# A change to a kernel

A Trainium2 kernel in raw Bass. Each change is traced through the code before it is run; then its result is given, and at the end why.

## The inputs

From the reference program:

~~~python
D_MODEL = 1024
BATCH = 1
SEQ = 1024
DEPTH = 1
DEC_BATCH = 1
DEC_SEQ = 64
PAST_LEN = 512
CHUNK = 64
CONV_W = 4
D_RNN = 1024
RG_BLOCKS = 8
RG_BW = D_RNN // RG_BLOCKS
RG_C = 8.0
D_ML = 2 * D_MODEL
H_ML = 8
DH_IN = D_ML // H_ML
DK = 128
DV = 256
D_FF = 4 * D_MODEL
EPS = 1e-6
IN_SIZES = (D_RNN, D_RNN, D_ML, D_ML, H_ML, H_ML, D_MODEL, D_MODEL)
D_IN_TOTAL = 2 * D_RNN + 2 * D_ML + 2 * H_ML + 2 * D_MODEL
kernel_name = 'hawk_mlstm_parallel_streaming_step'
~~~

The reference program's inputs, by name, type and shape:

~~~text
x_prompt: float32 [1, 1024, 1024]
x_sample: float32 [1, 64, 1024]
state_rglru_conv: float32 [1, 1, 3, 1024]
state_rglru_h: float32 [1, 1, 1024]
state_mlstm_conv: float32 [1, 1, 3, 2048]
state_mlstm_C: float32 [1, 1, 8, 256, 128]
state_mlstm_n: float32 [1, 1, 8, 128]
state_mlstm_m: float32 [1, 1, 8]
norm_mix: float32 [1, 1024]
w_in: float32 [1, 1024, 8208]
b_if: float32 [1, 16]
conv_rglru_w: float32 [1, 4, 1024]
conv_rglru_b: float32 [1, 1024]
rglru_wa: float32 [1, 8, 128, 128]
rglru_ba: float32 [1, 1024]
rglru_wx: float32 [1, 8, 128, 128]
rglru_bx: float32 [1, 1024]
rglru_lambda: float32 [1, 1024]
conv_mlstm_w: float32 [1, 4, 2048]
conv_mlstm_b: float32 [1, 2048]
mlstm_wq: float32 [1, 8, 256, 128]
mlstm_wk: float32 [1, 8, 256, 128]
mlstm_wv: float32 [1, 8, 256, 256]
w_branch_a: float32 [1, 1024, 1024]
w_branch_b: float32 [1, 2048, 1024]
w_out: float32 [1, 1024, 1024]
norm_mlp: float32 [1, 1024]
w_mlp_up: float32 [1, 1024, 4096]
w_mlp_down: float32 [1, 4096, 1024]
norm_final: float32 [1024]
~~~

## The kernel

This version passes the check below. Parts that the changes do not touch are left out, as marked.

~~~python
from contextlib import ExitStack
import numpy as np
import concourse.bass as bass
from concourse import mybir
F32 = mybir.dt.float32
F32R = mybir.dt.float32r
ACT = mybir.ActivationFunctionType
ALU = mybir.AluOpType
P = 128
D_MODEL = 1024
SEQ = 1024
DEC_SEQ = 64
CONV_W = 4
TAIL = CONV_W - 1
HEADS = 8
DK = 128
DV = 256
# ... lines 18 to 22 left out
KB = D_MODEL // P
# ... lines 24 to 27 left out
TILES = 3
TW = COLS // TILES
BANK = 512
CH = 128
NCH = SEQ // CH + 1
KEY0 = [CH * c for c in range(NCH - 1)] + [COLS - CH]
COL0 = [CH * c for c in range(NCH - 1)] + [SAMPLE0]
VW = DV + 1
VALUE_AT = [(c // 2, c % 2) for c in range(7)] + [(4, 0), (4, 1)]
CLEN = [CH] * (NCH - 1) + [DEC_SEQ]
CHUNK = 512
# ... lines 39 to 46 left out
W_HEAD = W_Z0 + 4
PER_HEAD = 10
# ... lines 49 to 60 left out
B_UNITS = 4 * B_GROUPS
# ... lines 62 to 72 left out
A_HD, B_HD = A_X0 + 2, B_X0 + 2
# ... lines 74 to 76 left out
MC = SEQ + DEC_SEQ
LAST_TILES = [(576, MC), (236, 576), (0, 236)]
LAST_W = max(hi - lo for lo, hi in LAST_TILES)
POOL_BLOCKS = (4, 0, 0)
# ... lines 81 to 84 left out
HT = HALF // 2
# ... lines 86 to 92 left out
ALL_GROUPS = UP_GROUPS + DOWN_GROUPS
# ... lines 94 to 136 left out
XC, R, I, TH, G, SQ, H, GG = range(8)
# ... lines 138 to 143 left out
GAP_COLS = slice(SEQ, SAMPLE0)
HB = COLS // 2
HBT = ((0, 274), (274, HB))
B_FIRST, B_SECOND = slice(0, HB), slice(HB, COLS)
# ... lines 148 to 157 left out
def build(nc, x_t, small_d, rowmask_d, w_d, c0_d, rows_d, mixa_d, y_d, conv_d, hlast_d, c_d, n_d, m_d):
    outer = ExitStack()
    sb_in = lambda st, name, shape, dt=F32: st.enter_context(nc.sbuf_tensor(name, shape, dt))
    sb = lambda name, shape, dt=F32: sb_in(outer, name, shape, dt)
    sem = lambda name: outer.enter_context(nc.semaphore(name))
    ps = outer.enter_context(nc.psum_tensor("ps", [P, 8, BANK], F32))
    slot_a, slot_b = ps[:, 0:3, 0:TW], ps[:, 3:6, 0:TW]
# ... lines 165 to 170 left out
    with ExitStack() as st:
        last_x = sb_in(st, "last_x", [P, KB, 2, MC], F32R)
# ... lines 173 to 176 left out
    sb("u_space", [P, 2 * KB * COLS])
    acc = sb("acc", [P, KB, COLS])
    w_raw = sb("w_raw", [P, 2, CHUNK])
# ... lines 180 to 186 stand in the diff
        b_hi4 = sb_in(st, "b_hi4", [P, CHUNK], F32R)
        b_lo4 = sb_in(st, "b_lo4", [P, CHUNK], F32R)
    rstd2 = sb("rstd2", [P, COLS])
    rstd = rstd2[:, 0:COLS]
    cso = sb("cso", [P, 24, 6])
    hso = sb("hso", [P, KB, 2])
    nso = sb("nso", [P, HEADS, 2])
    mso = sb("mso", [HEADS, 2])
    less = sb("less", [P, KB])
    with ExitStack() as st:
        p0 = sb_in(st, "p0", [P, 4, COLS])
# ... lines 198 to 217 left out
    with ExitStack() as st:
        xm_hi = sb_in(st, "xm_hi", [P, 2, COLS], F32R)
        xm_lo = sb_in(st, "xm_lo", [P, 2, COLS], F32R)
        xc_hi = sb_in(st, "xc_hi", [P, 2, COLS], F32R)
        xc_lo = sb_in(st, "xc_lo", [P, 2, COLS], F32R)
        preq = sb_in(st, "preq", [P, COLS + TAIL])
        vt = sb_in(st, "vt", [P, NCH * VW])
        bc = sb_in(st, "bc", [P, 3, COLS])
        cst = sb_in(st, "cst", [P, 2, VW])
        csm = sb_in(st, "csm", [P, VW])
        kt = sb_in(st, "kt", [P, 2, P])
        sw = sb_in(st, "sw", [P, 2, P])
        zw = sb_in(st, "zw", [P, 2, P])
        bp = sb_in(st, "bp", [P, 2, 8])
        ecol = sb_in(st, "ecol", [P, 2, NCH, HEADS])
# ... lines 233 to 238 stand in the diff
        b_rows = sb_in(st, "b_rows", [P, ROW_BUFS, COLS])
        b_hi3 = sb_in(st, "b_hi3", [P, CHUNK], F32R)
# ... lines 241 to 247 left out
        b_raw21 = sb_in(st, "b_raw21", [P, CHUNK])
# ... lines 249 to 256 left out
    with ExitStack() as st:
        act_hi = sb_in(st, "act_hi", [P, KB, COLS], F32R)
        act_lo = sb_in(st, "act_lo", [P, KB, COLS], F32R)
        tmp = sb_in(st, "tmp", [P, 4, COLS])
# ... lines 261 to 285 left out
    sq = tmp[:, 0, 0:2 * LAST_W].rearrange("p (a c) -> p a c", a=2)
# ... lines 287 to 300 left out
    res_s = [tmp[:, 1, 0:HALF]] * 3 + [stage[:, 0, 0:HALF]]
    last_t3 = stage[:, 2, 0:HALF]
    squares = [tmp[:, 2, 0:MC]] * (KB - 1) + [stage[:, 1, 0:MC]]
# ... lines 304 to 312 left out
    b_pairs = [ps[:].rearrange("p a b -> p (a b)")[:, 1024 * j + 238:1024 * j + 238 + HB] for j in range(4)]
    b_snap4 = small[:, 0:HB]
    y_quarters = z_rows.rearrange("p a (b c) -> p (a b) c", b=2)
    kz = bc[:, 2, :]
    vt3 = vt[:].rearrange("p (c v) -> p c v", v=VW)
# ... lines 318 to 325 left out
    s_va, s_k_mm, s_r_mm = sem("v_first_mm"), sem("k_mm"), sem("r_mm")
    s_out = sem("stored")
    s_const, s_const_dve = sem("constants_set"), sem("dve_constants_set")
# ... lines 329 to 333 left out
    (r_tap0, r_xhi, r_sq, r_th, r_tg, r_a, r_gain, r_yhi) = [sem("rg_" + n) for n in (
        "tap0", "x_hi", "sq", "th", "tg", "a", "gain", "y_hi")]
# ... lines 336 to 344 left out
    (m_xhi, m_tap0, m_sig, m_chi, m_e, m_kt, m_zs) = [sem("ml_" + n) for n in (
        "x_hi", "tap0", "sig", "c_hi", "e", "kt", "zs")]
    (m_bp, m_pad, m_xlo, m_conv, m_silu, m_clo, m_hcol, m_mask, m_qw, m_sw, m_c, m_rec, m_hn, m_y,
     m_cs, m_no) = [sem("ml_" + n) for n in (
# ... lines 349 to 359 stand in the diff
    g_gb, g_u = sem("early_gb_in"), sem("early_gb_scaled")
    b_acc = sem("branch_b_added")
# ... lines 362 to 365 left out
    r_raw11, r_raw12, r_raw21 = [sem("mlp_raw" + n) for n in ("11", "12", "21")]
# ... lines 367 to 374 left out
    f_mm, f_prod, f_acc, f_gain = [sem("final_" + n) for n in ("mm", "product", "added", "gain")]
# ... lines 376 to 379 left out
    x2_d = nc.dram_tensor("residual", (KB, P, MC), F32, kind="Internal").ap()
    forms_d = nc.dram_tensor("hid_forms", (DOWN_GROUPS * KEPT, P, 4, HALF), F32, kind="Internal").ap()
    late_d = nc.dram_tensor("late_forms", (18, P, HALF), F32, kind="Internal").ap()
    hid_d = nc.dram_tensor("hid", (KB, P, MC), F32, kind="Internal").ap()
    block = outer.enter_context(nc.Block())
    def as3(ap):
        return ap.rearrange("p (a b) -> p a b", a=TILES)
# ... lines 387 to 454 left out
    def last_rows(eng, piece):
        lo, hi = LAST_TILES[-1]
        js = slice(KB // LAST_PIECES * piece, KB // LAST_PIECES * (piece + 1))
        eng.wait_ge(f_yv, TILES + piece)
# ... lines 459 to 486 left out
    def _(sp):
# ... lines 488 to 542 left out
        def b_raw(dst, t, part, inc):
            group, r = divmod(t, 4)
            for first, end in ((0, 3), (3, 4)):
                at = D_HEAD + D_PER_HEAD * (4 * group + first) + (6 if 4 * group + first == LAST_HEAD else 10) + r
                src = w_d[at:at + D_PER_HEAD * (end - first - 1) + 1:D_PER_HEAD, :, part * P:(part + 1) * P]
                sp.dma_start(dst[:, first * P:end * P].rearrange("p (a m) -> p a m", m=P),
                             src.rearrange("a p m -> p a m")).then_inc(inc, 16)
# ... lines 550 to 554 left out
        def gb_fetch(first, end):
            for c in range(first, end):
                fetch(W_GB + c, c % 2, D_GB + (2 + c if c < 2 * GBS - 4 else 2 * KB - 4 + (0, 2, 1, 3)[c - 2 * GBS + 4]))
        gb_fetch(0, 3)
        sp.wait_ge(s_chunk, W_GB)
        sp.wait_ge(y_st, 32 * 4)
        sp.wait_ge(t_st, 16 * 4)
        b_load(B11)
        b_load(T1)
        b_raw(b_raw21[:], 0, 2, r_raw21)
        gb_fetch(3, 8)
        sp.wait_ge(m_y, 2 * HEADS)
        sp.wait_ge(m_o_mm, NCH * HEADS)
        b_load(T2)
        gb_fetch(8, 10)
        sp.wait_ge(t_st, 16 * HEADS)
# ... lines 571 to 577 stand in the diff
        sp.wait_ge(s_chunk, W_GB + 12)
        b_load(B21)
        b_load(T3)
        sp.wait_ge(s_wlo, W_GB + 14)
        b_raw(raw12, 0, 1, r_raw12)
        b_raw(b_raw22[1][:], 1, 3, r_raw22[1])
# ... lines 584 to 586 left out
        for t in range(1, B_UNITS + 1):
            if t < B_UNITS:
                if t > 1:
                    sp.wait_ge(v_lo, b_index(t - 2, P4) + 1)
                    b_raw(b_raw22[t % 2][:], t, 3, r_raw22[t % 2])
                sp.wait_ge(w_add, 4 * t - 1)
                b_raw(raw11, t, 0, r_raw11)
                sp.wait_ge(v_lo, b_index(t - 1, P7) + 1)
                b_raw(b_raw21[:], t, 2, r_raw21)
                sp.wait_ge(w_add, 4 * t)
                b_raw(raw12, t, 1, r_raw12)
# ... lines 598 to 688 left out
        def row(n):
# ... lines 690 to 695 left out
            sp.dma_start(stage[:, n % 2, 0:MC], x2_d[n]).then_inc(g_in[n % 2], 16)
# ... lines 697 to 728 left out
        for t, (lo, hi) in enumerate(LAST_TILES[:-1]):
            parts = [(f_yv, slice(POOL_BLOCKS[t], KB))] + ([(f_yp, slice(0, POOL_BLOCKS[t]))] if t == 0 else [])
            for done, js in parts:
                sp.wait_ge(done, t + 1)
                for c0, c1, at in ((lo, min(hi, SEQ), lo), (SEQ, hi, SAMPLE0)):
                    if c0 < c1:
                        sp.dma_start(y_d[js, :, at:at + c1 - c0].rearrange("j p c -> p j c"), acc[:, js, c0:c1])\
                            .then_inc(s_out, 16)
        for piece in (0, 2):
            last_rows(sp, piece)
        sp.wait_ge(s_out, 16 * (4 + TILES + 2 + LAST_PIECES))
# ... lines 740 to 746 stand in the diff
        def split(c, j, first, free=None):
            pool.wait_ge(s_raw[c], 16 * j + 16)
            if free is not None:
# ... lines 750 to 754 left out
            nc.gpsimd.tensor_tensor(w_lo[:, c, :], w_raw[:, c, :], w_hi[:, c, :].bitcast(F32),
                                    ALU.subtract).then_inc(s_wlo, 1)
# ... lines 757 to 759 left out
        nc.gpsimd.tensor_tensor(third_lo[:], third_raw[:], third_hi[:].bitcast(F32), ALU.subtract).then_inc(s_wlo, 1)
        pool.wait_ge(s_whi, 4)
        nc.gpsimd.tensor_tensor(fourth_lo[:], fourth_raw[:], fourth_hi[:].bitcast(F32), ALU.subtract).then_inc(s_wlo, 1)
# ... lines 763 to 765 left out
        split(1, 2, True)
        def both(i):
# ... lines 768 to 773 stand in the diff
                         (t_sums[:, 3, :], b21, t_sums[:, 1, :]))[n]
            if n == 0:
# ... lines 776 to 788 stand in the diff
            split(1, j + 3, False)
            y_sum(h, 2)
# ... lines 791 to 797 left out
        def b_weight_lo(q, src):
            s = b_weights(q)
            pool.wait_ge(v_hi, q + 1)
            nc.gpsimd.tensor_tensor(b_los[s], src, b_his[s].bitcast(F32), ALU.subtract).then_inc(v_lo, 1)
        def b_combine(out, x, y, op):
            nc.gpsimd.tensor_tensor(out, x, y, op).then_inc(w_add, 1)
        def b_sum1(t):
            pool.wait_ge(r_raw21, 32 * t + 32)
            pool.wait_ge(r_raw22[t % 2], 32 * (t // 2) + 32)
            b_combine(b_sum[:], b_raw21[:], b_raw22[t % 2][:], ALU.add)
        def b_sum3(t):
            pool.wait_ge(r_raw11, 32 * t + 32)
            pool.wait_ge(w_add, 4 * t + 1)
            b_combine(b_raw21[:], raw11, b_raw21[:], ALU.subtract)
        def b_sum2(t):
            pool.wait_ge(v_lo, b_index(t, P5) + 1)
            b_combine(b_sum[:], b_sum[:], raw11, ALU.subtract)
        def b_sum4(t):
            pool.wait_ge(r_raw12, 32 * t + 32)
            pool.wait_ge(v_lo, b_index(t, P6) + 1)
            b_combine(b_sum[:], raw12, b_sum[:], ALU.subtract)
# ... lines 819 to 827 left out
        for t in range(B_UNITS):
            final = t == B_UNITS - 1
            b_sum4(t)
            b_weight_lo(b_index(t, P7), b_raw21[:])
            if not final:
# ... lines 833 to 847 left out
        def lo(group, r, product, src):
            q, s = index(group, r, product), slot_of(group, r, product)
            pool.wait_ge(v_hi, q + 1 + B_PRODUCTS)
            nc.gpsimd.tensor_tensor(w_los[s], src, w_his[s].bitcast(F32), ALU.subtract).then_inc(v_lo, 1)
        def combine(out, a, b, op):
            nc.gpsimd.tensor_tensor(out, a, b, op).then_inc(w_add, 1)
        def sum1(group, r):
            u = 4 * group + r
            pool.wait_ge(r_raw21, 16 * u + 16 + B_RAWS)
# ... lines 857 to 869 left out
        def unit(group, r, final=False):
# ... lines 871 to 901 left out
        nc.gpsimd.tensor_tensor(w_los[0], raw11, w_his[0].bitcast(F32), ALU.subtract).then_inc(v_lo, 1)
# ... lines 903 to 921 left out
        for c in range(2 * KB):
            hi_c, lo_c = down_weights(c)
            pool.wait_ge(s_whi, W_MLP + c + 1)
            nc.gpsimd.tensor_tensor(lo_c, last_raws[c % 4], hi_c.bitcast(F32), ALU.subtract).then_inc(s_wlo, 1)
        for t, (lo, hi) in enumerate(LAST_TILES[:1]):
# ... lines 927 to 931 left out
    def _(pe):
        def weight_block(slot, k, last_k, chunk, ws, off, last, rhs_hi, rhs_lo, before=None, done=None, parts=None):
            if chunk is not None:
                pe.wait_ge(s_wlo, chunk + 1)
            if before is not None:
                before(k)
            hi, lo = (w[:, off:off + P] for w in parts or (w_hi[:, ws, :], w_lo[:, ws, :]))
            terms = list(enumerate(((hi, rhs_hi), (hi, rhs_lo), (lo, rhs_hi))))
            order = [(n, t) for n in range(3) for t in range(TILES)]
            for n, t in order:
                w, r = terms[n][1]
                mm = nc.tensor.matmul(slots[slot][:, t, :], w, r(k)[:, t * TW:(t + 1) * TW],
                                      start=(k == 0 and n == 0), stop=(k == last_k and n == 2))
            if last:
                mm.then_inc(s_chunk, 1)
            elif k == last_k and done is not None:
                mm.then_inc(done, 1)
        def product(slot, blocks, rhs_hi, rhs_lo, before=None, done=None):
            for k, (chunk, ws, off, last) in enumerate(blocks):
# ... lines 951 to 953 left out
        def full_odd(chunk):
            return [(c, 1 - ws, off, last) for c, ws, off, last in full(chunk)]
# ... lines 956 to 962 stand in the diff
            for c in range(NCH):
                mm = nc.tensor.matmul(ps[:, 6, c:c + 1], p0[:, 2, KEY0[c]:KEY0[c] + CH], ones[:, 0:1],
                                      start=True, stop=True)
            mm.then_inc(s_norm, 1)
        def broadcast(t):
# ... lines 968 to 974 stand in the diff
            pe.wait_ge(s_nhi, 1)
            pe.wait_ge(s_wlo, 1)
            for n, (w, x) in enumerate(((hi, u_hi), (lo, u_hi), (hi, u_lo))):
                if n == 2:
                    pe.wait_ge(s_nlo, 1)
                for t in range(TILES):
                    nc.tensor.matmul(slots[RG_SLOT[0][XR]][:, t, :], w, x[:, 0, t * TW:(t + 1) * TW],
                                     start=n == 0, stop=False)
        def first_xr(k):
            pe.wait_ge(s_nlo, k + 1)
            weight_block(RG_SLOT[0][XR], k, KB - 1, 2 if k == 4 else None, 0, (k % 4) * P, k % 4 == 3,
                         *U, parts=(third_hi, third_lo) if k >= 4 else None)
        def first_gr(k):
            weight_block(RG_SLOT[0][GR], k, KB - 1, (1, 3)[k // 4] if k % 4 == 0 else None, 1, (k % 4) * P, k % 4 == 3,
                         *U, parts=(fourth_hi, fourth_lo) if k >= 4 else None)
        def first_pair():
# ... lines 991 to 1000 left out
            for t in range(TILES):
                broadcast(t)
        def rg(i, first=False):
            for half in range(2):
# ... lines 1005 to 1016 left out
                if start:
                    pe.wait_ge(n_out, TILES)
# ... lines 1019 to 1038 left out
        def pair_of(chunk, a, b, out=None):
            pe.wait_ge(s_drA, a)
            product(0, full(chunk), *U)
            pe.wait_ge(s_drB, b)
            if out is not None:
                pe.wait_ge(m_oe, out)
            product(1, full(chunk + 2), *U)
# ... lines 1046 to 1048 left out
        for r, row in enumerate((EE, MASK)):
            for c in range(NCH):
                o = (r * NCH + c) * HEADS
                mm = nc.tensor.transpose(ps[:, 6, o:o + HEADS], acc[0:HEADS, row, KEY0[c]:KEY0[c] + CH],
                                         small[0:HEADS, S_ID:S_ID + HEADS])
        mm.then_inc(w_tr, 1)
        pair_of(W_Z0, A_X0 + 1, B_X0 + 1)
        def head(h, final=False):
            c0, a0, b0 = W_HEAD + PER_HEAD * h, A_HD + 4 * h, B_HD + 4 * h
            C = (lambda k: xc_hi[:, k, :], lambda k: xc_lo[:, k, :])
            pe.wait_ge(s_drA, a0)
            product(0, [(c0, 0, 0, False), (None, 0, P, False)], *C,
                    before=lambda k: pe.wait_ge(m_clo, 2 * h + k + 1), done=s_k_mm)
            pe.wait_ge(s_drB, b0)
            product(1, [(None, 0, 2 * P, False), (None, 0, 3 * P, True)], *C)
            pe.wait_ge(s_wlo, c0 + 2)
            pe.wait_ge(s_drA, a0 + 1)
            def scores(c):
                if c == 0:
                    pe.wait_ge(w_colz, 1)
                    pe.wait_ge(s_drB, b0 + 1)
                elif c == 1:
                    pe.wait_ge(s_drA, a0 + 2)
                k0, t0, n = KEY0[c], COL0[c], CLEN[c]
                nc.tensor.matmul(ps[:, 6 + c % 2, 0:n], kz[:, k0:k0 + CH], preq[:, t0:t0 + n], start=True, stop=True)
                nc.tensor.transpose(ps[:, 5 - 3 * (c % 2), 0:P], kz[:, k0:k0 + CH],
                                    small[:, S_ID:S_ID + P]).then_inc(m_s_mm, 1)
            for c in range(NCH):
# ... lines 1077 to 1079 left out
                out = ps[:, b, half * DV:(half + 1) * DV]
                k0 = KEY0[c]
                for cb in range(2):
                    wv_hi, wv_lo = (w[:, 1, cb * DV:(cb + 1) * DV] for w in (w_hi, w_lo))
                    x_hi, x_lo = (x[:, cb, k0:k0 + CH] for x in (xm_hi, xm_lo))
                    for n, (l, r) in enumerate(((x_hi, wv_hi), (x_hi, wv_lo), (x_lo, wv_hi))):
                        mm = nc.tensor.matmul(out, l, r, start=(cb == 0 and n == 0), stop=(cb == 1 and n == 2))
                if c in (5, 6):
                    mm.then_inc(s_va, 1)
            mm.then_inc(s_chunk, 1)
# ... lines 1090 to 1092 left out
            for c in range(NCH):
                t0, n = COL0[c], CLEN[c]
# ... lines 1095 to 1097 left out
                nc.tensor.matmul(ps[:, c % 2, 0:VW], kt[:, c % 2, :], vt3[:, c, :],
# ... lines 1099 to 1102 left out
                else:
                    if c == 1:
                        pe.wait_ge(s_drB, b0 + 2)
                    if c < NCH - 1:
                        pe.wait_ge(m_c, NCH * h + c)
# ... lines 1108 to 1138 stand in the diff
            if c < 2:
                pe.wait_ge(s_dr[i % 2], (A_GB, B_GB)[i % 2] + i // 2)
# ... lines 1141 to 1143 left out
        def b_multiply(q, f, group):
            s, out = b_weights(q), b_pairs[b_slot(q)]
            pe.wait_ge(v_lo, q + 1)
            for k in range(4):
# ... lines 1148 to 1150 left out
                for n, (l, x) in enumerate(((w_h, b_form[f][0]), (w_h, b_form[f][1]), (w_l, b_form[f][0]))):
                    for lo, hi in HBT:
                        mm = nc.tensor.matmul(out[:, lo:hi], l, x[:, k, lo:hi],
                                              start=(k == 0 and n == 0), stop=(k == 3 and n == 2))
            mm.then_inc(s_mm, 1)
        b_multiply(0, B11, 0)
        pe.wait_ge(s_drA, A_WO)
        for t in range(B_UNITS):
            group, final = t // 4, t == B_UNITS - 1
# ... lines 1160 to 1176 left out
            if not final:
# ... lines 1178 to 1183 left out
        for k in range(KB):
            for half in range(2):
# ... lines 1186 to 1190 left out
                weight_block(half, k, KB - 1, W_OUT + c if k % 4 == 0 else None, half, (k % 4) * P, k % 4 == 3, *A,
                             before=lambda k: pe.wait_ge(s_nlo, KB + k + 1), parts=(out_his[c], out_los[c]))
# ... lines 1193 to 1196 left out
        def multiply(group, r, product, ready):
            s, f, out = slot_of(group, r, product), OPERAND[product], bank(group, r, product)
            pe.wait_ge(v_lo, index(group, r, product) + 1 + B_PRODUCTS)
            for k in range(4):
                if ready is not None:
# ... lines 1202 to 1204 left out
                for n, (l, x) in enumerate(((w_h, form[f][0]), (w_h, form[f][1]), (w_l, form[f][0]))):
                    for t in range(2):
                        mm = nc.tensor.matmul(out[:, t, :], l, x[:, k, t * HT:(t + 1) * HT],
                                              start=(k == 0 and n == 0), stop=(k == 3 and n == 2))
            mm.then_inc(s_mm, 1)
        def mean_square(group, r):
# ... lines 1211 to 1221 stand in the diff
            start = isinstance(group, int) and group == 0
            if not (start and r == 0):
# ... lines 1224 to 1237 left out
            if not final:
# ... lines 1239 to 1257 left out
        def group_of(group, first, following_first=None, final=False):
            for r in range(4):
                unit(group, r, first if r == 0 else None, following_first if r == 3 else None,
                     final=final and r == 3)
        pe.wait_ge(s_drA, A_ML)
        pe.wait_ge(v_lo, 1 + B_PRODUCTS)
        for k in range(4):
            pe.wait_ge(s_nlo, LO_AT[0, B11, k])
            w_h, w_l = (w[:, k * P:(k + 1) * P] for w in (w_his[0], w_los[0]))
            for n, (l, x) in enumerate(((w_h, form[B11][0]), (w_h, form[B11][1]), (w_l, form[B11][0]))):
                for t in range(2):
                    mm = nc.tensor.matmul(pairs[0][:, t, :], l, x[:, k, t * HT:(t + 1) * HT],
                                          start=(k == 0 and n == 0), stop=(k == 3 and n == 2))
        mm.then_inc(s_mm, 1)
# ... lines 1272 to 1276 left out
        for group in range(UP_GROUPS, ALL_GROUPS):
            v = group - UP_GROUPS + 1
            group_of(group, by_pair(v), by_pair(v + 1), final=group == ALL_GROUPS - 1)
        def norm_tile(t):
            lo, hi = LAST_TILES[t]
# ... lines 1282 to 1288 stand in the diff
            lo, hi = LAST_TILES[t]
            w = down_weights(2 * n + k // 4)[term == 1][:, (k % 4) * P:(k % 4 + 1) * P]
            return nc.tensor.matmul(ps[:, q % LAST_BANKS, 0:hi - lo], w, last_x[:, k, int(term == 2), lo:hi],
# ... lines 1292 to 1306 left out
        for k in range(0, KB, 2):
            pe.wait_ge(s_nlo, LO_LAST + k + 2)
            for n in range(LAST_BANKS):
                last_term(n, k, 2, False, False)
                mm = last_term(n, k + 1, 2, False, k == KB - 2)
                if k == KB - 2:
                    mm.then_inc(f_mm, 1)
        for q in range(LAST_BANKS, KB * TILES):
            t, n = q // KB, q % KB
            pe.wait_ge(f_prod, q - LAST_BANKS + 1)
            for k in range(KB):
                if t == 0 and k % 4 == 0:
                    pe.wait_ge(s_wlo, W_MLP + 2 * n + k // 4 + 1)
                for term in (0, 2, 1):
                    mm = last_term(q, k, term, k == 0 and term == 0, k == KB - 1 and term == 1)
            mm.then_inc(f_mm, 1)
            if t and n == 1:
                norm_tile(t - 1)
# ... lines 1325 to 1333 stand in the diff
        def a(out, in_, f, inc, **kw):
            nc.scalar.activation(out, in_, f, **kw).then_inc(inc, 1)
# ... lines 1336 to 1338 left out
        act.wait_ge(s_const, 2)
        nc.scalar.activation(warm[:], eps_c[:], ACT.Exp)
        for j in range(KB):
# ... lines 1342 to 1345 left out
            a(p0[:, j % 2 if j else 2, :], acc[:, j, :], ACT.Square, s_sq)
# ... lines 1347 to 1354 left out
        a(rcol[:], ps[:, 6, 0:NCH], ACT.Sqrt, s_std, scale=1.0 / D_MODEL, bias=eps_c[:, 0:1])
        act.wait_ge(s_chunk, W_RG + 3)
        nc.scalar.activation(as3(rpre[:, TAIL:]), slots[RG_SLOT[0][XR]], ACT.Copy).then_inc(s_dr[RG_SLOT[0][XR]], 1)
        for t in range(TILES):
            act.wait_ge(n_bc, t + 1)
            a(rstd[:, t * TW:(t + 1) * TW], ps[:, (6, 7, 0)[t], 0:TW], ACT.Copy, n_out)
# ... lines 1361 to 1445 left out
        a(row(EM), row(EM), ACT.Ln, w_act, bias=ones[0:HEADS, 0:1])
# ... lines 1447 to 1454 left out
        for n, r in enumerate((AR, LF, EM)):
# ... lines 1456 to 1462 left out
        def xm(h):
            for cb in range(2):
# ... lines 1465 to 1467 left out
                a(conv1, preq[:, 0:COLS], ACT.Identity, m_tap0, scale=bp[:, cb, 0:1], bias=bp[:, cb, 4:5])
                a(xm_hi[:, cb, :], preq[:, TAIL:], ACT.Copy, m_xhi)
# ... lines 1470 to 1472 left out
                a(xc_hi[:, cb, :], conv1, ACT.Copy, m_chi)
        def load_head(h):
            one = bass.ds(h, 1)
            src = rows_d[one].rearrange("a r c -> a (r c)")
            act.dma_start(bc[:, 0:2, :].rearrange("p r c -> p (r c)"),
                          src[:, 0:2 * COLS].broadcast_to([P, 2 * COLS])).then_inc(m_bc, 16)
            act.dma_start(csm[:, 0:DV], c0_d[one].rearrange("a p v -> p (a v)")).then_inc(m_c0, 16)
# ... lines 1480 to 1485 left out
        flat = ps[:].rearrange("p a b -> p (a b)")
        def load(dram, n, dst, inc):
            act.dma_start(dst, dram[bass.ds(n, 1)].rearrange("a p c -> p (a c)")).then_inc(inc, 16)
        def head(h, last):
            c0 = W_HEAD + PER_HEAD * h
            em_row = rows_d[bass.ds(h, 1)].rearrange("a r c -> a (r c)")[:, 2 * COLS:]
# ... lines 1492 to 1498 stand in the diff
                .then_inc(s_drB, 1)
            act.dma_start(em[:, 0, :], em_row.broadcast_to([P, COLS])).then_inc(m_em, 16)
            act.wait_ge(m_mask, NCH * (h + 1))
            for s in (slice(0, SEQ), slice(SAMPLE0, COLS)):
                a(bc[:, 0, s], bc[:, 0, s], ACT.Exp, m_e)
            def keys(c):
# ... lines 1505 to 1507 left out
                a(kt[:, c % 2, :], ps[:, 5 - 3 * (c % 2), 0:P], ACT.Copy, m_kt, scale=hcol[:, 1, c:c + 1])
# ... lines 1509 to 1511 left out
            some_v = lambda lo, n: flat[:, lo * BANK:lo * BANK + n * DV].rearrange("p (c v) -> p c v", v=DV)
            nc.scalar.activation(vt3[:, 0:6, 0:DV], some_v(0, 6), ACT.Copy).then_inc(s_drA, 1)
            act.wait_ge(s_va, 2 * h + 2)
            nc.scalar.activation(vt3[:, 6:7, 0:DV], some_v(3, 1), ACT.Copy).then_inc(m_vt6, 1)
            act.wait_ge(s_chunk, c0 + 2)
            nc.scalar.activation(vt3[:, 7:NCH, 0:DV], some_v(4, NCH - 7), ACT.Copy).then_inc(s_drB, 1)
            keys(1)
# ... lines 1519 to 1528 stand in the diff
                   .then_inc(m_cout, 16)
            act.wait_ge(m_y, 2 * h + 2)
            one = bass.ds(h, 1) if not isinstance(h, int) else slice(h, h + 1)
# ... lines 1532 to 1534 left out
            if not last:
                act.wait_ge(m_o_mm, NCH * (h + 1))
                load_head(h + 1)
                xm(h + 1)
# ... lines 1539 to 1545 stand in the diff
        head(LAST_HEAD, True)
        def gate_store(n, row, count):
            a(acc[:, row, :], acc[:, row, :], ACT.Sigmoid, g_sig)
# ... lines 1549 to 1634 left out
        for t in range(B_UNITS):
            final = t == B_UNITS - 1
# ... lines 1637 to 1688 left out
        def keep(n):
            act.dma_start(x2_d[n], acc[:, n, 0:MC]).then_inc(o_st, 16)
# ... lines 1691 to 1774 left out
        def store_last(r):
# ... lines 1776 to 1779 left out
            act.dma_start(hid_d[r:KB:4].rearrange("b p c -> p b c"), acc[:, rows, 0:MC]).then_inc(h_st[r % 2], 16)
# ... lines 1781 to 1983 left out
        def final(t, n):
# ... lines 1985 to 2006 left out
    def _(dve):
        V = nc.vector
        def stt(out, in0, scalar, in1, op0, op1, inc):
            V.scalar_tensor_tensor(out, in0, scalar, in1, op0, op1).then_inc(inc, 1)
# ... lines 2011 to 2061 left out
        dve.wait_ge(n_out, TILES)
        def tails(pre, n, inc):
            o = cso[:, bass.ds(n, 1), :].rearrange("p a s -> p (a s)")
            V.tensor_copy(o[:, 0:TAIL], pre[:, SEQ:SEQ + TAIL]).then_inc(inc, 1)
# ... lines 2066 to 2105 left out
        def rg(i, half, last):
# ... lines 2107 to 2133 left out
            V.tensor_copy(o[:, 0:1], acc[:, H, SEQ - 1:SEQ]).then_inc(r_hs, 1)
# ... lines 2135 to 2212 left out
        def row_columns():
            dve.wait_ge(w_tr, 1)
            V.tensor_copy(ecol[:].rearrange("p r c h -> p (r c h)"), ps[:, 6, 0:2 * NCH * HEADS]).then_inc(w_col, 1)
            dve.wait_ge(w_col, 1)
            V.memset(ecol[0:CH - DEC_SEQ, 1, NCH - 1, :], 0.0).then_inc(w_colz, 1)
        def xm(h, chunk, drained, between=lambda step: None, first=False):
            V.tensor_copy(bp[:].rearrange("p a b -> p (a b)"), small[:, bass.ds(16 * h + S_ML, 16)])\
                .then_inc(m_bp, 1)
            def xm_out(cb):
                dve.wait_ge(s_chunk, chunk + 2 * cb + 2)
                rest(slots[cb], preq[:, TAIL:], s_dr[cb])
            xm_out(0)
            dve.wait_ge(m_bp, h + 1)
            for cb in range(2):
                other = between if cb else (lambda step: None)
                dve.wait_ge(s_dr[cb], drained[cb])
                V.tensor_copy(preq[:, SAMPLE0:SAMPLE0 + TAIL], bp[:, cb, 5:5 + TAIL]).then_inc(m_pad, 1)
                V.memset(preq[:, 0:TAIL], 0.0).then_inc(m_pad, 1)
                tails(preq, 2 * h + cb + KB, m_cs2)
                for k in range(1, CONV_W):
# ... lines 2233 to 2236 left out
                    stt(conv1, preq[:, k:k + COLS], bp[:, cb, k:k + 1], conv1, ALU.mult, ALU.add, m_conv)
                other(3)
                def low_part():
                    dve.wait_ge(m_xhi, 2 * h + cb + 1)
                    tt(xm_lo[:, cb, :], preq[:, TAIL:], xm_hi[:, cb, :].bitcast(F32), ALU.subtract, m_xlo)
# ... lines 2242 to 2255 left out
                tt(xc_lo[:, cb, :], conv1, xc_hi[:, cb, :].bitcast(F32), ALU.subtract, m_clo)
                if first and cb:
                    low_part()
        def z_out(h, chunk, blocks=(0, 1)):
            for cb in blocks:
# ... lines 2261 to 2267 stand in the diff
        z_out(0, W_Z0)
        dve.wait_ge(w_colz, 1)
        def head(h, last):
            c0, a0, b0 = W_HEAD + PER_HEAD * h, A_HD + 4 * h, B_HD + 4 * h
            V.tensor_copy(hcol[:].rearrange("p r c -> p (r c)"),
                          ecol[:, :, :, bass.ds(h, 1)].rearrange("p r c a -> p (r c a)")).then_inc(m_hcol, 1)
            V.tensor_copy(csm[:, DV:], small[:, bass.ds(h + S_N0, 1)]).then_inc(m_cs, 1)
            dve.wait_ge(m_clo, 2 * h + 2)
            V.memset(vt3[:, :, DV:], 1.0).then_inc(m_one, 1)
            dve.wait_ge(m_bc, 16 * h + 16)
            V.tensor_copy(dec[:, 0:NCH - 1], bc[:, 1, CH - 1:SEQ:CH]).then_inc(m_dec, 1)
            V.tensor_copy(dec[:, NCH - 1:], bc[:, 1, COLS - 1:COLS]).then_inc(m_dec, 1)
            dve.wait_ge(m_hcol, h + 1)
            for c in range(NCH):
                t, n = slice(COL0[c], COL0[c] + CLEN[c]), CLEN[c]
                mask = small[:, S_MASK:S_MASK + n] if c < NCH - 1 else small[:, S_MASK8:S_MASK8 + n]
                stt(bc[:, 0, t], bc[:, 0, t], hcol[:, 0, c:c + 1], mask, ALU.add, ALU.add, m_mask)
            dve.wait_ge(s_drB, b0 + 1)
            dve.wait_ge(m_dec, 2 * h + 2)
            tt(bc[:, 1, :], bc[:, 1, :], preq[:, 0:COLS], ALU.mult, m_qw)
            def weigh(c):
                t0, n = COL0[c], CLEN[c]
                dve.wait_ge(m_s_mm, NCH * h + c + 1)
                dve.wait_ge(m_e, 2 * h + 2)
                if c >= 2:
                    dve.wait_ge(m_o_mm, NCH * h + c - 1)
                tt(sw[:, c % 2, 0:n], ps[:, 6 + c % 2, 0:n], bc[:, 0, t0:t0 + n], ALU.mult, m_sw)
            weigh(0)
            weigh(1)
            for c in range(NCH):
                t0, n = COL0[c], CLEN[c]
                dve.wait_ge(m_u_mm, NCH * h + c + 1)
                new = ps[:, c % 2, 0:VW]
# ... lines 2301 to 2303 left out
                elif c < NCH - 1:
                    dve.wait_ge(m_c, NCH * h + c)
                    stt(cst[:, (c + 1) % 2, :], cst[:, c % 2, :], dec[:, c:c + 1], new, ALU.mult, ALU.add, m_c)
                else:
                    dve.wait_ge(m_c0, 16 * h + 16)
                    dve.wait_ge(m_cs, h + 1)
                    stt(cst[:, 1, :], csm[:], dec[:, c:c + 1], new, ALU.mult, ALU.add, m_c)
                if c + 1 < NCH:
                    t1, n1 = COL0[c + 1], CLEN[c + 1]
                    state = csm if c + 2 == NCH else cst[:, (c + 1) % 2, :]
                    dve.wait_ge(m_c, NCH * h + c + 1)
# ... lines 2315 to 2323 stand in the diff
            o = nso[:, bass.ds(h, 1), :].rearrange("p a s -> p (a s)")
# ... lines 2325 to 2331 stand in the diff
            dve.wait_ge(m_rec, 3 * h + 1)
            tt(r, kz, r, ALU.max, m_rec)
            dve.wait_ge(m_rec, 3 * h + 2)
            V.reciprocal(r, r).then_inc(m_rec, 1)
# ... lines 2336 to 2342 stand in the diff
            if not last:
                xm(h + 1, c0 + 2, (a0 + 3, b0 + 3), lambda step: z_out(h + 1, c0 + 6, (0,)) if step == 5 else None)
                z_out(h + 1, c0 + 6, (1,))
        loop(dve, LAST_HEAD, lambda h: head(h, False))
        head(LAST_HEAD, True)
        def gb_out(i):
# ... lines 2349 to 2355 stand in the diff
                hi, lo = (part[:, 2 * half:2 * half + 2, :] for part in b_form[f])
                dve.wait_ge(b_fhi, b_lo_at(g, f, half))
                tt(lo, lo.bitcast(F32), hi.bitcast(F32), ALU.subtract, b_flo)
# ... lines 2359 to 2388 left out
        def mix_lo(n):
            dve.wait_ge(s_nhi, KB + n + 1)
            tt(act_lo[:, n, :], acc[:, n, :], act_hi[:, n, :].bitcast(F32), ALU.subtract, s_nlo)
# ... lines 2392 to 2401 left out
        for t in range(B_UNITS):
            n0, n1 = 2 * (t % 4), 2 * (t % 4) + 1
# ... lines 2404 to 2427 left out
            else:
                final = t == B_UNITS - 1
# ... lines 2430 to 2455 left out
        V.memset(tmp[:, 3, :], 0.0).then_inc(s_zero, 1)
# ... lines 2457 to 2604 left out
        def recip(step):
            w = slice(step * MC // 3, (step + 1) * MC // 3)
            dve.wait_ge(n2_dr, 3)
            V.reciprocal(tmp[:, 3, w], tmp[:, 3, w]).then_inc(s_rstd, 1)
# ... lines 2609 to 2699 left out
        for group in range(UP_GROUPS + 1, ALL_GROUPS):
            for r in range(4):
                u, part1, part2 = 4 * group + r, snap1[:], snap2[:]
                final = (group, r) == (ALL_GROUPS - 1, 3)
# ... lines 2704 to 2736 left out
        V.memset(tmp[:, 1, :], 0.0).then_inc(s_zero, 1)
# ... lines 2738 to 2888 left out
~~~

## The check

Each version is built for the chip and then run in the instruction-level simulator with its race detector on. The run must end, and the outputs must be finite and agree with the reference within bounds. A version can fail by a data race, a semaphore race, a deadlock, NaN or inf, wrong values, a read of memory that it has not written, or a refusal by the build. The simulator fills memory that was never written with NaN and refuses most reads of bytes that still belong to an earlier tile.

## Change 1, to the kernel above

~~~diff
--- before.py
+++ after.py
@@ -180,7 +180,8 @@
     w_hi = sb("w_hi", [P, 2, CHUNK], F32R)
     w_lo = sb("w_lo", [P, 2, CHUNK], F32R)
     small = sb("small", [P, S_COLS])
-    ones = sb("ones", [P, P])
+    ones_r = sb("ones", [P, P], F32R)
+    ones = ones_r[:].bitcast(F32)
     eps_c = sb("eps_c", [P, 1])
     warm = sb("warm", [P, 1])
     with ExitStack() as st:
@@ -233,6 +234,8 @@
         hcol = sb_in(st, "hcol", [P, 2, NCH])
         dec = sb_in(st, "dec", [P, NCH])
     em = acc[:, EM_ROW:EM_ROW + 1, :]
+    DEN = (slice(CH, 4 * CH), slice(4 * CH, SEQ))
+    zw_hi, zw_lo = xc_hi[:, 0, :], xc_lo[:, 0, :]
     z_rows = acc[:, 0:2, :]
     with ExitStack() as st:
         b_high = [[sb_in(st, f"bform{f}_{part}", [P, 4, HB], F32R) for part in ("hi", "lo")] for f in range(4, 7)]
@@ -349,11 +352,13 @@
          "params", "pads", "x_lo", "conv", "silu", "c_lo", "head_cols", "masked", "qw", "scores_w", "state", "rec",
          "h", "y", "sample_n", "n_out")]
     m_s_mm, m_u_mm, m_o_mm = sem("scores_mm"), sem("state_mm"), sem("h_mm")
+    OUTS = NCH + 2
     m_one, m_z, m_oe = sem("ml_v_ones"), sem("ml_z"), sem("ml_o_out")
     m_em = sem("ml_exp_m_in")
     m_bc, m_c0, m_cout = sem("rows_in"), sem("sample_state_in"), sem("states_stored")
     s_zero = sem("sums_zeroed")
     m_vt6 = sem("seventh_value_chunk")
+    SUMS = 6
     y_st, t_sum, t_st = sem("y_stored"), sem("y_combined"), sem("y_sums_stored")
     g_sig, g_st = sem("gb_sigmoid"), sem("gb_stored")
     g_in = [sem(f"row_in{j}") for j in range(2)]
@@ -571,7 +576,7 @@
         b_raw(b_raw22[0][:], 0, 3, r_raw22[0])
         sp.wait_ge(m_cout, 32 * HEADS + 16)
         sp.wait_ge(m_no, 2 * HEADS)
-        sp.wait_ge(m_oe, NCH * HEADS)
+        sp.wait_ge(m_oe, OUTS * HEADS)
         gb_fetch(10, 2 * GBS)
         sp.wait_ge(s_wlo, W_GB + 13)
         b_raw(raw11, 0, 0, r_raw11)
@@ -740,7 +745,7 @@
         sp.wait_ge(m_cout, 32 * HEADS + 16)
     @block.gpsimd
     def _(pool):
-        nc.gpsimd.memset(ones[:], 1.0).then_inc(s_const, 1)
+        nc.gpsimd.memset(ones, 1.0).then_inc(s_const, 1)
         nc.gpsimd.memset(eps_c[:], EPS).then_inc(s_const, 1)
         one = ones[:, 0:1].broadcast_to([P, CHUNK])
         pool.wait_ge(s_const, 1)
@@ -768,6 +773,11 @@
             split(0, i + 3, False)
             split(1, i + 3, False)
         loop(pool, W_HEAD // 2 - 3, both)
+        def denominator_lo(h, n):
+            pool.wait_ge(m_zs, 4 * h + 2 + n + 1)
+            s = DEN[n]
+            nc.gpsimd.tensor_tensor(zw_lo[:, s], preq[:, s], zw_hi[:, s].bitcast(F32),
+                                    ALU.subtract).then_inc(t_sum, 1)
         def y_sum(h, n):
             b11, b12, b21, b22 = (y_quarters[:, j, :] for j in range(4))
             out, x, y = ((t_sums[:, 0, :], b12, b11), (t_sums[:, 2, :], b22, b12), (t_sums[:, 1, :], b22, t_sums[:, 0, :]),
@@ -776,13 +786,16 @@
                 pool.wait_ge(m_y, 2 * h + 2)
                 pool.wait_ge(t_st, 16 * h)
             elif n > 1:
-                pool.wait_ge(t_sum, 4 * h + (1 if n == 2 else 3))
+                pool.wait_ge(t_sum, SUMS * h + (3 if n == 2 else 5))
             nc.gpsimd.tensor_tensor(out, x, y, ALU.subtract).then_inc(t_sum, 1)
         def head_chunks(h):
             j = (PER_HEAD // 2) * h + W_HEAD // 2
             for p in range(3):
                 split(0, j + p, False)
                 split(1, j + p, False)
+                if p == 1:
+                    denominator_lo(h, 0)
+                    denominator_lo(h, 1)
             y_sum(h, 0)
             split(0, j + 3, False)
             y_sum(h, 1)
@@ -956,7 +969,7 @@
         U = (lambda k: u_hi[:, k, :], lambda k: u_lo[:, k, :])
         pe.wait_ge(s_const, 1)
         for _ in range(20):
-            nc.tensor.matmul(ps[:, 7, 0:P], ones[:], ones[:], start=True, stop=True)
+            nc.tensor.matmul(ps[:, 7, 0:P], ones, ones, start=True, stop=True)
         def first_norm():
             pe.wait_ge(s_const, 2)
             pe.wait_ge(s_ssum, KB - 1)
@@ -968,7 +981,7 @@
             pe.wait_ge(n_diag, 2)
             if t == 2:
                 pe.wait_ge(*rg_free(GA, 0, 0))
-            nc.tensor.matmul(ps[:, (6, 7, 0)[t], 0:TW], ones[:], p0[:, 3, t * TW:(t + 1) * TW],
+            nc.tensor.matmul(ps[:, (6, 7, 0)[t], 0:TW], ones, p0[:, 3, t * TW:(t + 1) * TW],
                              start=True, stop=True).then_inc(n_bc, 1)
         def first_block():
             hi, lo = w_hi[:, 0, 0:P], w_lo[:, 0, 0:P]
@@ -1108,31 +1121,39 @@
                     else:
                         pe.wait_ge(m_c0, 16 * h + 16)
                 if c >= 2:
-                    pe.wait_ge(m_oe, NCH * h + c - 1)
+                    pe.wait_ge(m_oe, OUTS * h + c - 1)
                 state = None if c == 0 else csm if c == NCH - 1 else cst[:, c % 2, :]
                 for j in range(2):
                     out = ps[:, 3 + c % 2, j * P:j * P + n]
-                    nc.tensor.matmul(out, vt3[:, c, j * P:(j + 1) * P], sw[:, c % 2, 0:n],
-                                     start=True, stop=state is None)
+                    mm = nc.tensor.matmul(out, vt3[:, c, j * P:(j + 1) * P], sw[:, c % 2, 0:n],
+                                          start=True, stop=state is None)
                     if state is not None:
-                        nc.tensor.matmul(out, state[:, j * P:(j + 1) * P], bc[:, 1, t0:t0 + n],
+                        mm = nc.tensor.matmul(out, state[:, j * P:(j + 1) * P], bc[:, 1, t0:t0 + n],
                                          start=False, stop=True)
-                if c:
+                if c == NCH - 1:
                     pe.wait_ge(m_z, (NCH - 1) * h + c)
-                nc.tensor.matmul(ps[:, 3 + c % 2, 2 * P:2 * P + n], ones[:], (zw if c else sw)[:, c % 2, 0:n],
-                                 start=True, stop=True).then_inc(m_o_mm, 1)
+                if c in (0, NCH - 1):
+                    mm = nc.tensor.matmul(ps[:, 3 + c % 2, 2 * P:2 * P + n], ones, (zw if c else sw)[:, c % 2, 0:n],
+                                          start=True, stop=True)
+                mm.then_inc(m_o_mm, 1)
                 if c + 2 < NCH:
                     scores(c + 2)
+            pe.wait_ge(t_sum, SUMS * h + 2)
+            for n, s in enumerate(DEN):
+                out = ps[:, 6 + n, 0:s.stop - s.start]
+                nc.tensor.matmul(out, ones_r[:], zw_hi[:, s], start=True, stop=False)
+                mm = nc.tensor.matmul(out, ones_r[:], zw_lo[:, s], start=False, stop=True)
+            mm.then_inc(s_k_mm, 1)
             pe.wait_ge(m_c, NCH * h + NCH)
-            if final:
-                pe.wait_ge(m_oe, NCH * h + NCH)
-            else:
-                pair_of(c0 + 2, a0 + 2, b0 + 2, NCH * h + NCH)
+            if not final:
+                pair_of(c0 + 2, a0 + 2, b0 + 2, OUTS * h + NCH)
                 pair_of(c0 + 6, a0 + 3, b0 + 3)
         loop(pe, LAST_HEAD, head)
         head(LAST_HEAD, True)
         for i in range(GBS - 2):
             pe.wait_ge(s_dr[i % 2], (A_GB, B_GB)[i % 2] + i // 2)
+            if i == 1:
+                pe.wait_ge(m_oe, OUTS * HEADS)
             product(i % 2, full(W_GB + 2 * i), *U)
         for c in range(4):
             i = GBS - 2 + c % 2
@@ -1211,11 +1232,11 @@
             b = 2 * slot_of(group, r, P4)
             pe.wait_ge(s_ssum, 2 * KB - 1)
             if r == 1:
-                nc.tensor.matmul(ps[:, b, :], ones[:], tmp[:, 3, 0:BANK], start=True, stop=True)
-                nc.tensor.matmul(ps[:, b + 1, :], ones[:], tmp[:, 3, BANK:2 * BANK], start=True, stop=True)\
+                nc.tensor.matmul(ps[:, b, :], ones, tmp[:, 3, 0:BANK], start=True, stop=True)
+                nc.tensor.matmul(ps[:, b + 1, :], ones, tmp[:, 3, BANK:2 * BANK], start=True, stop=True)\
                     .then_inc(s_norm, 1)
             else:
-                nc.tensor.matmul(ps[:, b, 0:MC - 2 * BANK], ones[:], tmp[:, 3, 2 * BANK:MC], start=True, stop=True)\
+                nc.tensor.matmul(ps[:, b, 0:MC - 2 * BANK], ones, tmp[:, 3, 2 * BANK:MC], start=True, stop=True)\
                     .then_inc(s_norm, 1)
         def unit(group, r, ready, ready_next, final=False):
             u = 4 * group + r
@@ -1282,7 +1303,7 @@
             pe.wait_ge(s_ssum, 2 * KB - 1 + KB * t + KB)
             if t >= 2:
                 pe.wait_ge(s_std, 1 + t - 1)
-            nc.tensor.matmul(ps[:, 6 + t % 2, 0:hi - lo], ones[:], tmp[:, 1, lo:hi], start=True, stop=True)\
+            nc.tensor.matmul(ps[:, 6 + t % 2, 0:hi - lo], ones, tmp[:, 1, lo:hi], start=True, stop=True)\
                 .then_inc(s_norm, 1)
         def last_term(q, k, term, first, last):
             t, n = q // KB, q % KB
@@ -1325,9 +1346,9 @@
         lo, hi = LAST_TILES[-1]
         out = ps[:, 6 + (TILES - 1) % 2, 0:hi - lo]
         pe.wait_ge(s_ssum, 2 * KB - 1 + KB * TILES - 1)
-        nc.tensor.matmul(out, ones[:], tmp[:, 1, lo:hi], start=True, stop=False)
+        nc.tensor.matmul(out, ones, tmp[:, 1, lo:hi], start=True, stop=False)
         pe.wait_ge(s_sq, 2 * KB + KB * TILES)
-        nc.tensor.matmul(out, ones[:], sq[:, (KB * TILES - 1) % 2, 0:hi - lo], start=False, stop=True)\
+        nc.tensor.matmul(out, ones, sq[:, (KB * TILES - 1) % 2, 0:hi - lo], start=False, stop=True)\
             .then_inc(s_norm, 1)
     @block.scalar
     def _(act):
@@ -1492,7 +1513,7 @@
             for cb in range(2):
                 act.wait_ge(s_dr[cb], (A_HD, B_HD)[cb] + 4 * h)
                 a(z_rows[:, cb, :], z_rows[:, cb, :], ACT.Sigmoid, m_zs)
-            act.wait_ge(s_k_mm, h + 1)
+            act.wait_ge(s_k_mm, 2 * h + 1)
             nc.scalar.activation(as3(kz), slot_a, ACT.Copy).then_inc(s_drA, 1)
             act.wait_ge(s_chunk, c0 + 1)
             nc.scalar.activation(as3(preq[:, 0:COLS]), slot_b, ACT.Copy, scale=float(DK) ** -0.5)\
@@ -1519,10 +1540,20 @@
             for c in range(NCH):
                 t0, n = COL0[c], CLEN[c]
                 act.wait_ge(m_o_mm, NCH * h + c + 1)
-                o = ps[:, 3 + c % 2, 0:3 * P].rearrange("p (j t) -> p j t", j=3)[:, :, 0:n]
-                a(bc[:, 0:3, t0:t0 + n], o, ACT.Copy, m_oe)
+                parts = 3 if c in (0, NCH - 1) else 2
+                if parts == 2:
+                    act.wait_ge(m_z, (NCH - 1) * h + c)
+                o = ps[:, 3 + c % 2, 0:parts * P].rearrange("p (j t) -> p j t", j=parts)[:, :, 0:n]
+                a(bc[:, 0:parts, t0:t0 + n], o, ACT.Copy, m_oe)
                 if c + 2 < NCH:
                     keys(c + 2)
+                if c in (2, 6):
+                    s = DEN[c // 6]
+                    act.wait_ge(m_z, (NCH - 1) * h + c + 1)
+                    a(zw_hi[:, s], preq[:, s], ACT.Copy, m_zs)
+            act.wait_ge(s_k_mm, 2 * h + 2)
+            for n, s in enumerate(DEN):
+                a(kz[:, s], ps[:, 6 + n, 0:s.stop - s.start], ACT.Copy, m_oe)
             act.wait_ge(m_c, NCH * (h + 1))
             for s in range(2):
                 act.dma_start(c_d[bass.ds(h + HEADS * s, 1)].rearrange("a p v -> p (a v)"), cst[:, s, 0:DV])\
@@ -1539,7 +1570,7 @@
             else:
                 act.wait_ge(s_rowmask, 32)
                 act.dma_start(acc[:, EARLY_ROW, :], gb_d).then_inc(g_gb, 16)
-            act.wait_ge(t_sum, 4 * h + 4)
+            act.wait_ge(t_sum, SUMS * h + SUMS)
             dst = y_forms_d[B_AT[T1]:B_AT[T1] + 4, :, one, :].rearrange("f p a c -> p f (a c)")
             act.dma_start(dst, t_sums[:]).then_inc(t_st, 16)
         loop(act, LAST_HEAD, lambda h: head(h, False))
@@ -2261,7 +2292,7 @@
                 dve.wait_ge(s_chunk, chunk + 2 * cb + 2)
                 if cb == 0:
                     dve.wait_ge(y_st, 32 * h)
-                    dve.wait_ge(t_sum, 4 * h)
+                    dve.wait_ge(t_sum, SUMS * h)
                 rest(slots[cb], z_rows[:, cb, :], s_dr[cb])
         xm(0, W_X0, (A_X0 + 1, B_X0 + 1), first=True)
         dve.wait_ge(w_st, 48)
@@ -2315,9 +2346,8 @@
                     dve.wait_ge(m_cs, h + 1)
                     dve.wait_ge(m_qw, h + 1)
                     dve.wait_ge(m_sw, NCH * h + c + 2)
-                    if c >= 1:
-                        dve.wait_ge(m_o_mm, NCH * h + c)
-                    stt(zw[:, (c + 1) % 2, 0:n1], bc[:, 1, t1:t1 + n1], state[:, DV:VW],
+                    out = zw[:, 0, 0:n1] if c + 2 == NCH else preq[:, t1:t1 + n1]
+                    stt(out, bc[:, 1, t1:t1 + n1], state[:, DV:VW],
                         sw[:, (c + 1) % 2, 0:n1], ALU.mult, ALU.add, m_z)
                 if c + 2 < NCH:
                     weigh(c + 2)
@@ -2325,7 +2355,7 @@
             dve.wait_ge(m_c, NCH * (h + 1))
             for s in range(2):
                 V.tensor_copy(o[:, s:s + 1], cst[:, s, DV:DV + 1]).then_inc(m_no, 1)
-            dve.wait_ge(m_oe, NCH * (h + 1))
+            dve.wait_ge(m_oe, OUTS * (h + 1))
             dve.wait_ge(m_em, 16 * h + 16)
             r = em[:, 0, :]
             stt(r, kz, -1.0, r, ALU.mult, ALU.max, m_rec)
@@ -2336,7 +2366,7 @@
             dve.wait_ge(m_rec, 3 * h + 3)
             tt(bc[:, 0:2, :], bc[:, 0:2, :], em[:].broadcast_to([P, 2, COLS]), ALU.mult, m_hn)
             dve.wait_ge(m_hn, h + 1)
-            dve.wait_ge(m_zs, 2 * h + 2)
+            dve.wait_ge(m_zs, 4 * h + 2)
             tt(z_rows, z_rows, bc[:, 0:2, :], ALU.mult, m_y)
             dve.wait_ge(m_y, 2 * h + 1)
             V.memset(z_rows[:, :, GAP_COLS], 0.0).then_inc(m_y, 1)
@@ -2349,7 +2379,7 @@
             dve.wait_ge(s_chunk, W_GB + 2 * i + 2 + (i == GBS - 2))
             if GB_ROW[i] < 2:
                 dve.wait_ge(y_st, 32 * HEADS)
-                dve.wait_ge(t_sum, 4 * HEADS)
+                dve.wait_ge(t_sum, SUMS * HEADS)
             rest(slots[i % 2], acc[:, GB_ROW[i], :], s_dr[i % 2])
         def b_form_lo(g, f):
             for half in range(2):
~~~

### Trace

1. The hunks, in order.
 - `ones_r` becomes F32R, and `ones` is its F32 view.
 - `DEN` is columns 128:512 and 512:1024. `zw_hi` and `zw_lo` alias `xc_hi[:, 0, :]` and `xc_lo[:, 0, :]`.
 - `OUTS` = 11 counts `m_oe` per head. `SUMS` = 6 counts `t_sum` per head.
 - SP waits for `OUTS * HEADS`. The gpsimd memset goes through the view.
 - Pool adds `denominator_lo` twice, after `p == 1`. The y_sum counts shift.
 - PE drops the middle-chunk ones matmuls and adds F32R sums in banks 6 and 7. `s_k_mm` becomes 2 per head. The final `m_oe` wait moves to `i == 1`.
 - ACT evacuates 2 parts for chunks 1 to 7, writes `zw_hi`, then copies banks 6 and 7 into `kz`.
 - DVE writes z into `preq`, drops an `m_o_mm` wait, and updates its counts.

2. Counts.
 - `m_oe` rises by 9 chunk copies and 2 sum copies, which is 11. PE's `OUTS * h + c - 1` asks for c-1 chunk copies, and `OUTS * h + NCH` asks for all nine.
 - `t_sum` rises by 2 low parts and 4 y sums. n=2 needs n=0, the third increment, and waits for 6h+3. n=3 needs n=2, the fifth, and waits for 6h+5.
 - `m_zs` rises by 2 sigmoids and 2 splits. DVE waits for 4h+2, pool for 4h+3 and 4h+4.
 - `s_k_mm` reaches 2h+1 for the keys and 2h+2 for the sums.
 - Each of these has one incrementing engine in the printed lines, so no count is met by a foreign increment.

3. Does DVE overwrite queries in `preq` that PE still needs? In trip c=0 it writes columns 128:256. `scores(1)` read them, and `weigh(1)` waited for `m_s_mm` at 9h+2, which sits on the transpose issued after that matmul. PE matmuls complete in order. At c=3 it writes 512:640, and `weigh(4)` ran at the end of trip 2. At c=6 it writes 896:1024, and `weigh(7)` ran in trip 5. At c=7 the output is `zw[:, 0, 0:n1]`, which PE's chunk 8 reads with c % 2 = 0. The sample queries stay untouched. The other query reader is the `m_qw` multiply, and `dve.wait_ge(m_qw, h + 1)` precedes the write.

4. What did the removed `dve.wait_ge(m_o_mm, NCH * h + c)` protect? It guarded the old `zw` slots, which chunks 1 to 7 no longer use. For `cst`, trip c overwrites the slot chunk c-1's output read. `m_u_mm` at 9h+c+1 is a later PE matmul than that output, so the read is over, including trip 8 against chunk 7. For `sw`, `weigh(c)` keeps its own `m_o_mm` wait. The z read of the same slot two chunks earlier is on DVE itself, before later self-waited `m_c` instructions on a strict FIFO queue.

5. PE no longer waits for `m_z` on chunks 1 to 7. The `sw` read already stood before that wait, so its guard lies elsewhere, partly in left-out lines. State reads keep `m_c`. The u matmul of chunk c rewrites bank c%2, last read in DVE trip c-2. Chunk c-1 already waited for `m_c` at 9h+c-1.

6. ACT can now evacuate chunk c before z has read `bc[:, 1]`. `act.wait_ge(m_z, (NCH - 1) * h + c)` asks for the z of chunks 1 to c, so chunk c is covered. For c=8, PE itself waits for 8h+8. Chunk 0 has no z. That race question is answered by the added wait.

7. Split contents. After c=2, ACT waits for 8h+3, chunks 1, 2 and 3, columns 128:512. After c=6 it waits for 8h+7, through chunk 7, columns 512:1024. Everything in `DEN` is written. Does ACT stall in a circle? At c=2 the z of chunk 3 needs DVE trip 2, hence u of chunk 2, hence `keys(2)`, issued at c=0. It also needs `scores(3)`, issued after chunk 1's output. At c=6 the needs are `keys(6)` from c=4 and `scores(7)` after chunk 5. All precede the stall.

8. The alias on `xc_hi` and `xc_lo`. The K and Q products read them. ACT waited for `s_chunk` at c0+1 before writing `preq`, so both products are finished. The next head's ACT write to `xc_hi` follows `s_k_mm` at 2h+2. DVE's write to `xc_lo` and `preq` follows `m_oe` at 11(h+1), which comes after those sum matmuls, and they wait for pool through `t_sum`. Readers on PE, ACT and pool are all done.

9. Pool order. `denominator_lo` waits on ACT after pairs p=0 and p=1 are split. Before its sums PE needs only chunks c0 and c0+1 of weights, so pool holds nothing PE requires. Chunks c0+4 onward come later. In the last head the same order asks SP only for already fetched chunks. No cycle appears. Lines inside `split` are left out.

10. Banks 6 and 7. The sums have 384 and 512 fp32 columns, each within a 2 KiB bank. PE reached chunk 8's `m_z` wait at 8h+8, after `weigh(8)` and `weigh(7)` had read both. Each bank holds one group with start then stop. Next-head `scores(0)` waits for `s_drB` b0+1, an ACT instruction after the bank reads. The Trainium skill's PSUM page asks for guarding by bank, and that is met.

11. `kz` is filled at 0:128 and at the samples by the 3-part copies, and at 128:1024 by the sum copies. The last key chunk overlaps the end of chunk 7, but `scores(8)` finishes before `s_k_mm`. The gap columns keep earlier finite key data and y there is zeroed. DVE reads `kz` after `OUTS * (h + 1)`.

12. The tail. With `final`, PE goes straight to GB product 0 in banks 0 to 2. `m_c` at 9h+9 freed banks 0 and 1, and chunk 7's keys were copied before its u matmul, so bank 2 is free. Product 1 in banks 3 to 5 waits for all 88 `m_oe`. SP's T2 load follows `m_y` at 16, which follows DVE's `m_oe` wait, so later tenants of this SBUF space come after the new reads.

13. Operands. Pool subtracts SBUF into SBUF, as for other low parts. Both matmul sides are F32R. 1.0 is exact, and hi plus lo keeps the precision used elsewhere. `ones_r` is written by an F32 memset through a view and read as F32R. Whether the builder wants an F32R-typed producer there is something the Trainium skill does not say. Slicing `ones` as a view works in the printed uses. Uses in left-out lines cannot be checked.

14. Weighing. No printed wait is short, and the chains through `m_z`, `m_zs`, `t_sum`, `s_k_mm` and `m_oe` are complete. The riskiest new access is ACT's overwrite of `bc[:, 1]` next to DVE's z read, which is covered by the added `m_z` wait. The residual doubt is a build refusal over the F32-written `ones_r`. The forecast is a pass.

Verdict before the run: it passes the check (chance of passing: 73 in 100).

### Result

The version failed with a data race.

~~~text
RaceCondition: Single-core race (core 0)
WRITE(xc_lo) without proper synchronization with prior op WRITE(bform5_lo) that updates x_in2 to 32, but this WRITE only waited on x_in2 >= 16. The prior op is SDMA packets on HWDGE queue of SP (qSPDynamicHW) engines 0,1,2,3,4,5,6,7,8,9,10,11,12,13,14,15 (#170 on engine 0).
Prior Instruction I-461 :  SP DMACopy out=[dt.float32@bform5_lo_set:[[2184, 128], [1, 2184]]] in=[dt.float32@y_forms_set+1677312:[[4368, 128], [1, 2184]]] queue=qSPDynamicHW mode=Copy oob_is_err=True cce_op=AluOpType.bypass single_packet=False ant_dge_precooked=True  update:S[x_in2]+=16
Current Instruction I-1228 :  PL TensorTensor wait:S[ml_zs]>=R[Pool_tmp_1225] out=[dt.float32r@xc_lo_set+128:[[2184, 128], [1, 384]]] in=[dt.float32@preq_set+128:[[1095, 128], [1, 384]], dt.float32@xc_hi_set+128:[[2184, 128], [1, 384]]] op=AluOpType.subtract  update:S[y_combined]++1
~~~

## Trying a fix

Pool's split write to `xc_lo`, columns 128:512, is unordered with SP's load into `bform5_lo`. The equal row of 2184 elements and the order of declarations put the two tiles on the same bytes, likely exactly. The load is one of SP's first pair, likely `b_load(T1)`: later loads follow `m_y` at 16. SP guards that pair with `s_chunk` at `W_GB`, which proves only that the last head's key, query and value products have read their operands. The change's `zw_hi` and `zw_lo` reuse `xc_hi` and `xc_lo` after that point, so steps 8 and 12 missed this tenant. The load needs to follow the last denominator matmul. `s_k_mm` at `2 * HEADS` says so, and through `t_sum` covers Pool. Waiting before both loads avoids guessing which form is tile 5.

~~~diff
--- before.py
+++ after.py
@@ -565,4 +565,5 @@
         sp.wait_ge(y_st, 32 * 4)
         sp.wait_ge(t_st, 16 * 4)
+        sp.wait_ge(s_k_mm, 2 * HEADS)
         b_load(B11)
         b_load(T1)
~~~

The sixteenth `s_k_mm` increment follows Pool's last low part and PE's last read of it, so the load can no longer meet either. The new risk is a circle through SP. Pool needs only chunks `W_GB` and `W_GB + 1` before `denominator_lo`, and `gb_fetch(0, 3)` issues those ahead of the wait, so none is expected. Left-out users of these bytes, and a later fault in the tail, remain possible. A pass is likely. Chance of passing: 83 in 100.

The patched version passed the check.

The run confirms that the wait closes the race and that no circle through SP arises in the simulator; the patched version was not run on a chip. It cures the fault but orders more than needed: whichever of the pair does not use tile 5, `b_raw21` and `gb_fetch(3, 8)` also wait for the last head's sums. "Pool needs only chunks `W_GB` and `W_GB + 1`" rests on left-out lines, and so do the value of `W_GB` and the tile that each `b_load` fills.

## Why change 1 failed

The deciding rule is that only semaphore waits and drains, and what follows from them, order a DMA against an engine's accesses. Before the change the last printed `xc` readers were the key and query products, which finish before the `s_chunk` count, and z sat in `zw`. A chip would be exposed too: the loaded form or the sums could be corrupted (not run).

The trace in hindsight. Step 12 went wrong: "SP's T2 load follows `m_y` at 16 ... so later tenants of this SBUF space come after the new reads". It checked one load and spoke for all. `b_load(B11)` and `b_load(T1)` stand earlier in the same printed SP block, behind waits on `s_chunk` at `W_GB` and on the store counts of only four heads.

Step 8 closed with "Readers on PE, ACT and pool are all done". It looked at the next head only, never at SP or at the last head, where no next head exists.

Step 14's "No printed wait is short" is therefore false: its list of complete chains left out the one that frees the space for SP. The doubt it kept instead, a refusal over `ones_r`, did not occur: the patched version keeps that line.

To carry over. When a change reuses an old buffer later in its life, list every later tensor that shares its bytes. Check each write into them, by a DMA or by an engine, against the new last access, in the last loop trip too.
